# A change to a kernel

A Trainium2 kernel in raw Bass. Each change is traced through the code before it is run; then its result is given, and at the end why.

## The inputs

From the reference program:

~~~python
D_MODEL = 1024
BATCH = 1
SEQ = 512
DEPTH = 1
MEM_LEN = 256
HEAD_DIM = 64
EPS = 1e-6
A_HEADS = 6
A_PATTERNS = ((128, 1), (512, 4), (2048, 16))
N_BUCKETS = 32
REL_MAX_DIST = 2048
B_HEADS = 4
B_KEY_DIM = 64
B_VAL_DIM = 96
B_CHUNK = 64
C_HEADS = 4
N_EXPERTS = 64
TOP_K = 8
N_GROUPS = 8
TOPK_GROUPS = 4
EXPERT_HIDDEN = 256
SHARED_HIDDEN = 256
ROUTED_SCALE = 2.5
MOE_BLOCK = 128
A_WIDTH = A_HEADS * HEAD_DIM
B_QK_WIDTH = B_HEADS * B_KEY_DIM
B_WIDTH = B_HEADS * B_VAL_DIM
C_WIDTH = C_HEADS * HEAD_DIM
N_BRANCHES = 3
IN_SPLITS = (A_WIDTH, A_WIDTH, A_WIDTH, B_QK_WIDTH, B_QK_WIDTH, B_WIDTH, B_WIDTH, C_WIDTH, N_BRANCHES * D_MODEL)
IN_WIDTH = sum(IN_SPLITS)
kernel_name = 'hybrid_dilated_hgrn2_memxattn_moe_block'
_drawn_inputs = setup_inputs
def setup_inputs(seed: int = 0) -> dict:
    key = jax.random.key(seed)
    ks = jax.random.split(key, 24)
    f32 = jnp.float32
    def nrm(k, shape, scale):
        return jax.random.normal(k, shape, f32) * scale
    def gain(k, shape):
        return 1.0 + 0.02 * jax.random.normal(k, shape, f32)
    L = DEPTH
    return {
        'x': nrm(ks[0], (BATCH, SEQ, D_MODEL), 1.0),
        'mem': nrm(ks[1], (BATCH, MEM_LEN, D_MODEL), 1.0),
        'attn_norm_g': gain(ks[2], (L, D_MODEL)),
        'w_in': nrm(ks[3], (L, D_MODEL, IN_WIDTH), D_MODEL ** -0.5),
        'q_norm_a': gain(ks[4], (L, HEAD_DIM)),
        'k_norm_a': gain(ks[5], (L, HEAD_DIM)),
        'rel_bias': nrm(ks[6], (N_BUCKETS, A_HEADS), 0.1),
        'lb_logits': nrm(ks[7], (DEPTH + 1, B_QK_WIDTH), 0.5),
        'out_norm_b': gain(ks[8], (L, B_WIDTH)),
        'mem_norm_g': gain(ks[9], (L, D_MODEL)),
        'w_mem_kv': nrm(ks[10], (L, D_MODEL, 2 * C_WIDTH), D_MODEL ** -0.5),
        'q_norm_c': gain(ks[11], (L, HEAD_DIM)),
        'k_norm_c': gain(ks[12], (L, HEAD_DIM)),
        'w_branch_a': nrm(ks[13], (L, A_WIDTH, D_MODEL), A_WIDTH ** -0.5),
        'w_branch_b': nrm(ks[14], (L, B_WIDTH, D_MODEL), B_WIDTH ** -0.5),
        'w_branch_c': nrm(ks[15], (L, C_WIDTH, D_MODEL), C_WIDTH ** -0.5),
        'w_out': nrm(ks[16], (L, D_MODEL, D_MODEL), D_MODEL ** -0.5),
        'ffn_norm_g': gain(ks[17], (L, D_MODEL)),
        'w_router': nrm(ks[18], (L, D_MODEL, N_EXPERTS), D_MODEL ** -0.5),
        'router_bias': nrm(ks[19], (L, N_EXPERTS), 0.01),
        'w_exp_up': nrm(ks[20], (L, N_EXPERTS, D_MODEL, 2 * EXPERT_HIDDEN), D_MODEL ** -0.5),
        'w_exp_down': nrm(ks[21], (L, N_EXPERTS, EXPERT_HIDDEN, D_MODEL), EXPERT_HIDDEN ** -0.5),
        'w_shared_up': nrm(ks[22], (L, D_MODEL, 2 * SHARED_HIDDEN), D_MODEL ** -0.5),
        'w_shared_down': nrm(ks[23], (L, SHARED_HIDDEN, D_MODEL), SHARED_HIDDEN ** -0.5),
    }
def setup_inputs(seed=0):
    import zlib
    import numpy as np
    out = dict(_drawn_inputs(seed))
    spreads = {}
    factors = {'q_norm_a': 3.409, 'mem_norm_g': 2.954, 'q_norm_c': 3.559}
    for name, (base, spread) in spreads.items():
        noise = np.random.default_rng([zlib.crc32(name.encode()), seed]).standard_normal(out[name].shape)
        drawn = base * np.exp(spread * noise) if base else spread * noise
        out[name] = __import__('jax').numpy.asarray(drawn.astype(out[name].dtype))
    for name, factor in factors.items():
        out[name] = (out[name] * factor).astype(out[name].dtype)
    return out
~~~

## The kernel

This version passes the check below. Parts that the changes do not touch are left out, as marked.

~~~python
from contextlib import ExitStack
import numpy as np
import concourse.bass as bass
from concourse import mybir
F32 = mybir.dt.float32
F32R = mybir.dt.float32r
I32 = mybir.dt.int32
U32 = mybir.dt.uint32
ALU = mybir.AluOpType
ACT = mybir.ActivationFunctionType
AX = mybir.AxisListType
P = 128
D, T, M = 1024, 512, 256
KD, NT, NM = D // P, T // P, M // P
HD = 64
AW, BK, BV, CW = 6 * HD, 4 * HD, 4 * 96, 4 * HD
VD = 96
EPS = 1e-6
LEVELS = 7
E, FH = 64, 256
# ... lines 21 to 23 left out
SPAN = T + P
QA, KA, VA, QB, IB, OG, QC, GATES = 0, 384, 768, 1152, 1664, 2048, 2432, 2688
A_PAIRS, C_PAIRS = 3, 2
UNITS = 2 * NT
EARLY = 3 * KD - (A_PAIRS + C_PAIRS) * UNITS // 2
ROWS = 96
DMA_ENGINES = 16
# ... lines 31 to 39 stand in the diff
SETS = E // PER
TO_INT = 12582912.0
def shape_constants():
# ... lines 43 to 46 left out
    d = T - 1 - np.arange(SPAN)
# ... lines 48 to 52 left out
    last = np.where(times > 0, np.log(np.maximum(times, 1)), MASKED)
# ... lines 54 to 65 left out
def up_at(n, j, first=False):
    return j if first and n == 0 else BLOCKS * n - 1 + j
def down_at(n, last=False):
# ... lines 69 to 75 left out
def build(nc, io, out, const, u_dram, table_dram, debug=None):
    ctx = ExitStack()
    with ctx:
        def sem(name):
            return ctx.enter_context(nc.semaphore(name))
# ... lines 81 to 84 left out
        def at(offset, *shape):
            return view(arena[:, offset:offset + int(np.prod(shape))], *shape)
        def take(*shape):
            offset = top[0]
            top[0] += int(np.prod(shape))
            assert top[0] <= words, top[0]
            return offset
        square_at = take(6, P)
# ... lines 93 to 99 stand in the diff
        small = at(take(320), 320)
        x_at = take(NT, D)
        x_tok = at(x_at, NT, D)
        hT_at = take(KD, T)
        bias_at = take(6, T)
        bias = at(bias_at, 6, T)
        ring_at = take(3, KD, T)
        gates_at = take(3 * KD, T)
        gates = at(gates_at, 3 * KD, T)
        qa_at, ka_at, va_at = take(NT, AW), take(NT, AW), take(NT, AW)
# ... lines 110 to 112 left out
        ib_at, og_at = take(NT, BV), take(NT, BV)
# ... lines 114 to 118 left out
        qkT = at(qkT_at, 2, T)
        logits_at = take(2, T)
        logits, probs, probsT = at(logits_at, 2, T), at(take(2, T), 2, T), at(take(2, T), 2, T)
# ... lines 122 to 178 left out
        lo_hot = rounded("lo_hot", gates_at + 4096, NT, E, DMA_ENGINES)
        half_words = 2 * SETS * SHARE * 3 * PER
# ... lines 181 to 192 stand in the diff
        hidT = rounded("hidT", logits_at + 2048 + 768, 2, 2, 2 * ROWS)
        hid = at(qa_at, 2, FH)
        e_tanh = at(qa_at + 512, 2, FH)
        e_act = at(qa_at + 1024, 2, FH)
        most = small[:, 308:309]
        most_i = small[:, 309:310].bitcast(I32)
        rel = small[:, 312:318]
        eps = small[:, 298:299]
        ps = [ctx.enter_context(nc.psum_tensor(f"bank{n}", [P, 512], F32)) for n in range(8)]
        c_in = [sem(f"const_in{n}") for n in range(12)]
        x_in = [sem(f"x_in{t}") for t in range(NT)]
        mem_in = sem("mem_in")
        front_in = [sem(f"front_in{s}") for s in range(2)]
        front_high, front_low, front_used = map(sem, ("front_high", "front_low", "front_used"))
        f_done, f_high, f_low, gains_done, gains_out = map(sem, ("f_done", "f_high", "f_low", "gains_done", "gains_out"))
        table_out, hankel_in = sem("table_out"), sem("hankel_in")
        x_squared, x_rooted, x_normed, mem_normed = map(sem, ("x_squared", "x_rooted", "x_normed", "mem_normed"))
        unit_done, unit_out = sem("unit_done"), sem("unit_out")
        v_step = sem("v_step")
        lb_in_exp, lb_exp = sem("lb_in_exp"), sem("lb_exp")
        f_exp, f_ready, q_tanh, log_ready = map(sem, ("f_exp", "f_ready", "q_tanh", "log_ready"))
        diff_ready, expo_ready, kq_ready = map(sem, ("diff_ready", "expo_ready", "kq_ready"))
        level_done, level_taken = sem("level_done"), sem("level_taken")
        inc_done, state_ready = sem("inc_done"), sem("state_ready")
        qk_summed, qk_rooted = sem("qk_summed"), sem("qk_rooted")
        o_summed, o_rooted, og_tanh, c_summed, c_rooted = map(sem, ("o_summed", "o_rooted", "og_tanh", "c_summed", "c_rooted"))
        staged, pair_done, pair_out = map(sem, ("staged", "pair_done", "pair_out"))
        qk_done, max_ready, exp_done, pT_done, pT_out, pv_done, y_done = map(
            sem, ("qk_done", "max_ready", "exp_done", "pT_done", "pT_out", "pv_done", "y_done"))
        gate_done, gate_tanh, gate_out = map(sem, ("gate_done", "gate_tanh", "gate_out"))
        x_again, s_down_in = sem("x_again"), sem("s_down_in")
        yT_done, yT_high, yT_low, mix_done, mix_taken, mixed, mixT_high, mixT_low = map(
            sem, ("yT_done", "yT_high", "yT_low", "mix_done", "mix_taken", "mixed", "mixT_high", "mixT_low"))
        x1_done, x1_ready, x1_squared, x1_rooted, u_ready = map(sem, ("x1_done", "x1_ready", "x1_squared", "x1_rooted", "u_ready"))
        u_stored, uT_done, uT_high, uT_low, router_high, router_low = map(
            sem, ("u_stored", "uT_done", "uT_high", "uT_low", "router_high", "router_low"))
        r_done, r_tanh, r_turned, picked_ready, place_done, routed = map(sem, ("r_done", "r_tanh", "r_turned", "picked_ready", "place_done", "routed"))
        s_up, s_tanhed, s_hidden, s_hidT_done, s_hidT_out, s_down, out_ready, out_stored = map(
            sem, ("s_up", "s_tanhed", "s_hidden", "s_hidT_done", "s_hidT_out", "s_down", "out_ready", "out_stored0"))
        out_stored = [out_stored, sem("out_stored1")]
        raw_in = [sem(f"raw_in{s}") for s in range(SLOTS)]
        high_done, low_done, block_used = sem("high_done"), sem("low_done"), sem("block_used")
        place_split, hot_ready, set_done, own_ready, folded, index_ready = map(
            sem, ("place_split", "hot_ready", "set_done", "own_ready", "folded", "index_ready"))
        gather_in = [sem(f"gather_in{n}") for n in range(2)]
# ... lines 238 to 245 stand in the diff
        def block_shape(w):
            if w < G0:
# ... lines 248 to 271 left out
        def one(e):
            return slice(e, e + 1) if isinstance(e, int) else bass.ds(e, 1)
# ... lines 274 to 289 left out
        def _(sp):
# ... lines 291 to 332 left out
            with sp.Fori(0, (B0 - G0) // 2 - 1) as i:
                for q in range(2):
                    sp.wait_ge(front_low, i * 2 + (G0 + q + 1))
# ... lines 336 to 340 left out
            sp.wait_ge(max_ready, A_PAIRS * UNITS)
# ... lines 342 to 353 left out
            sp.dma_start(s_down_w[:, :, :], w_sdn).then_inc(s_down_in, 16)
            up_src = io["w_exp_up"][0].rearrange("e (p j k) n -> p e j (k n)", p=P, j=2)
            dn_src = io["w_exp_down"][0].rearrange("e (p k) n -> p e (k n)", p=P)
            def load(src, k, u):
                s = k % SLOTS
                if not isinstance(u, int) or k >= SLOTS:
                    sp.wait_ge(block_used, u + (k - SLOTS + 1))
                elif s < 4:
                    sp.wait_ge(x1_done, 2 * NT)
                elif s < 6:
# ... lines 364 to 383 stand in the diff
                    store_rows(up_at(n, j, first), u)
                if not first or n:
                    load(dn_src[:, e - 1, :], down_at(n - 1), u)
                    store_rows(down_at(n - 1), u)
            def load_pass(u0):
                for n in range(TURN):
                    load_turn(n, n, u0, True)
                with sp.Fori(1, E // TURN) as g:
                    for n in range(TURN):
                        load_turn(g * TURN + n, n, u0 + g * (BLOCKS * TURN))
                load(dn_src[:, E - 1, :], BLOCKS * TURN - 1, u0 + BLOCKS * (E - TURN))
            load_pass(0)
            sp.wait_ge(routed, 1)
            fullest = sp.value_load(most_i[0:1, 0:1], min_val=0, max_val=T)
            with sp.If(fullest > ROWS):
                with sp.Fori(1, PASSES) as r:
                    with sp.If(fullest > r * ROWS):
                        sp.wait_ge(index_ready, r + 1)
                        load_pass(r * (BLOCKS * E))
        @block.gpsimd
        def _(pool):
# ... lines 405 to 407 left out
            for n, name in enumerate(("q_norm_a", "k_norm_a", "q_norm_c", "k_norm_c")):
                for half in range(2):
                    pool.dma_start(gain_rows[16 + n:17 + n, half * HD:(half + 1) * HD], io[name]).then_inc(c_in[1], 16)
# ... lines 411 to 417 stand in the diff
            def wait_pass(semaphore, r, scale, plus):
                if isinstance(r, int):
                    pool.wait_ge(semaphore, plus)
                else:
                    pool.reg_mul(target, turn, scale)
                    pool.reg_add(target, target, plus)
                    pool.wait_ge(index_ready, 1)
                    pool.wait_ge(semaphore, target)
            def gather(e, r):
                if e >= 2:
                    wait_pass(gT_done, r, E, e - 1)
# ... lines 429 to 443 stand in the diff
                    gather(e, r)
                for e in range(E):
                    if e + 4 < E:
                        gather(e + 4, r)
# ... lines 448 to 466 stand in the diff
                return nc.scalar.activation(o, i, ACT.Copy, **kw)
            def high_block(w):
                if w >= S0:
                    act.wait_ge(*((mixed, KD) if w == S0 else (x1_done, 2 * NT)))
                elif w >= 2:
# ... lines 472 to 474 left out
            for t in range(NT):
                act.wait_ge(x_in[t], 16)
                nc.scalar.activation(xn[:, t, :], x_tok[:, t, :], ACT.Square,
                                     accum_out=small[:, t:t + 1]).then_inc(x_squared, 1)
# ... lines 479 to 486 left out
            def feature_major(f):
                act.wait_ge(f_done, f + 1)
                dst, src = (hT[0][:, f, :], ps[4 + f % 4][:, :]) if f < KD else (memT[0][:, f - KD, :], ps[4 + f % 4][:, 0:M])
                copy(dst, src, scale=gains[:, f:f + 1]).then_inc(f_high, 1)
# ... lines 491 to 493 left out
            for k in range(2):
                act.wait_ge(unit_done, k + 1)
                copy(table[0:6, k * T:min(SPAN, (k + 1) * T)], ps[k][0:6, 0:min(T, SPAN - k * T)]).then_inc(unit_out, 1)
# ... lines 497 to 530 left out
            def take_unit(kind, k):
                n = number[kind, k]
                bank = ps[n % 4]
# ... lines 534 to 544 left out
                else:
                    dst, width = token_major[kind]
# ... lines 547 to 576 left out
            nc.scalar.activation(small[:, 236:260], small[:, 212:236], ACT.Sqrt, bias=eps,
                                 scale=1.0 / HD).then_inc(c_rooted, 1)
# ... lines 579 to 591 left out
            def attention(i, dilated, last_pair=False):
                pairs = 0 if dilated else A_PAIRS
                n0 = i * UNITS + pairs * UNITS
                act.wait_ge(pair_done, i + (pairs + 1))
                copy(qkT[:, 0, :], ps[0][:, :], scale=gains[:, (16 if dilated else 18):(17 if dilated else 19)]).then_inc(pair_out, 1)
# ... lines 597 to 603 stand in the diff
                                         accum_out=small[:, 288 + j % 2:289 + j % 2]).then_inc(exp_done, 1)
                def gate_of(k):
                    gate(k, i * 4 + (pairs * 4 + EARLY + k + 1))
                def high_gates(q):
# ... lines 608 to 621 stand in the diff
                        high_gates(0)
                    elif j == 4:
                        gate_of(2)
                    elif j == 6:
                        gate_of(3)
# ... lines 627 to 648 left out
            def root_tokens(t):
                act.wait_ge(x1_ready, NT + t + 1)
                nc.scalar.activation(u_tok[:, t, :], x_tok[:, t, :], ACT.Square,
                                     accum_out=small[:, t:t + 1]).then_inc(x1_squared, 1)
# ... lines 653 to 670 left out
            for t in range(NT):
                act.wait_ge(s_up, t + 1)
                nc.scalar.activation(s_hid[:, t, :], up_bank(t)[:, 0:FH], ACT.Tanh, scale=0.5).then_inc(s_tanhed, 1)
            def shared():
                for t in range(NT):
# ... lines 676 to 679 left out
                    if t == 0:
                        high(0, 0, 0)
                    elif t == 2:
# ... lines 683 to 689 stand in the diff
                copy(high_part[k % HIGHS], raw[k % SLOTS]).then_inc(high_done, 1)
            def high_tokens(n, m):
# ... lines 692 to 695 left out
            def gate_tanh_of(n, m, used):
                act.wait_ge(block_used, used)
                nc.scalar.activation(e_tanh[0:ROWS, n % 2, :], ps[2 + 3 * (n % 2)][0:ROWS, 0:FH], ACT.Tanh,
                                     scale=0.5).then_inc(tanh_done, 1)
# ... lines 700 to 718 stand in the diff
                if ups:
                    high_tokens(n + 2, m + 2)
                if downs:
                    high(down_at(n + 1, last), u, round0)
            def expert_pass(m0, u0, rounds, between=None, r=0):
                if between:
                    between()
                else:
                    high(0, u0, rounds)
                    high(1, u0, rounds)
                high_tokens(0, m0)
                high(2, u0, rounds)
                high(3, u0, rounds)
                gate_tanh_of(0, m0, u0 + 2)
                high_tokens(1, m0 + 1)
                high(4, u0, rounds)
                for n in range(TURN):
                    expert(n, m0 + n, u0, rounds, start=n == 0)
                with act.Fori(1, E // TURN - 1) as g:
                    for n in range(TURN):
                        expert(n, m0 + (g * TURN + n), u0 + g * (BLOCKS * TURN), rounds + g * ROUNDS)
                last = E - TURN
                for n in range(TURN):
                    expert(n, m0 + (last + n), u0 + BLOCKS * last, rounds + last // TURN * ROUNDS, last=True)
                result(TURN - 1, m0 + (E - 1), u0 + BLOCKS * E)
            expert_pass(0, 0, 0, shared)
            fullest = act.value_load(most_i[0:1, 0:1], min_val=0, max_val=T)
# ... lines 746 to 750 left out
        def _(dve):
            v = nc.vector
            steps = [0]
            def then(ins):
                steps[0] += 1
                ins.then_inc(v_step, 1)
                dve.wait_ge(v_step, steps[0])
# ... lines 758 to 881 left out
            for c in range(NT - 1):
                dve.wait_ge(inc_done, c + 1)
                for b in range(2):
                    for hh in range(2):
                        rows = slice(hh * HD, (hh + 1) * HD)
# ... lines 887 to 910 left out
            def stage(i, dilated):
                q_src, k_src = (qa, ka) if dilated else (qc, kv)
                heads = 6 if dilated else 4
                roots = [(small[:, 116:140], small[:, 140:164]), (small[:, 260:276], small[:, 276:284])][not dilated]
                for which, (src, root) in enumerate(zip((q_src, k_src), roots)):
                    tiles = NM if which and not dilated else NT
                    o_v = staging[:, which, 0:tiles, :].rearrange("p t (h e) -> p t h e", e=HD)
                    for t in range(tiles):
                        s_v = src[:, t, bass.ds(i * P, P)].rearrange("p (h e) -> p h e", e=HD)
                        r_v = root[:, bass.ds(i * 2 + t * heads, 2)]
                        v.tensor_tensor(o_v[:, t], s_v, bcast(r_v.unsqueeze(2), P, 2, HD), ALU.mult).then_inc(staged, 1)
            def gate(h, which, done):
                dve.wait_ge(gate_tanh, done)
                v.tensor_scalar(gates[:, bass.ds(which, 1), :].rearrange("p a b -> p (a b)"), ps[6 + h % 2][:, :],
                                0.5, 0.5, ALU.mult, ALU.add).then_inc(gate_out, 1)
# ... lines 926 to 936 left out
            def attention(i, dilated, base, following):
                pairs = 0 if dilated else A_PAIRS
                n0 = i * UNITS + pairs * UNITS
                q_src = qa if dilated else qc
                k = [0]
                def then(ins):
                    k[0] += 1
                    ins.then_inc(v_step, 1)
                    dve.wait_ge(v_step, base + k[0])
                def low_gates(q, half):
                    dve.wait_ge(front_high, i * 2 + (pairs * 2 + G0 + EARLY // 2 + 2 + q + 1))
                    raw_part, high_part, low_part = (a[:, KD // 2 * half:KD // 2 * (half + 1), :]
                                                     for a in (raw_block(G0 + q), *split_block(G0 + q)))
                    return v.tensor_tensor(low_part, raw_part, high_part.bitcast(F32), ALU.subtract)
                def gate_of(k):
# ... lines 952 to 991 stand in the diff
            attention(A_PAIRS - 1, True, steps[0], (0, False))
            steps[0] += a_turn
            for i in range(C_PAIRS):
                assert attention(i, False, steps[0], (i + 1, False) if i + 1 < C_PAIRS else None) == c_turn
                steps[0] += c_turn
# ... lines 997 to 1006 left out
            for m in range(KD):
# ... lines 1008 to 1014 left out
                v.tensor_tensor(gates[:, KD + m, :], gates[:, KD + m, :], gates[:, 2 * KD + m, :], ALU.add).then_inc(mixed, 1)
# ... lines 1016 to 1154 left out
            def own_parts(r):
                dve.wait_ge(set_done, r + 1)
                for g, sets in ((0, 3), (3, 3), (6, 2)):
                    bank, c0 = set_bank(g)
                    src = view(bank[:, c0:c0 + sets * 144], sets, SHARE * 3, PER)
                    dst = own_part.rearrange("p k v (g e) -> p g (k v) e", e=PER)[:, g:g + sets]
                    last = v.tensor_tensor(dst, src, bcast(own[:, None, None, :], P, sets, SHARE * 3, PER), ALU.mult)
                last.then_inc(own_ready, 1)
# ... lines 1163 to 1175 stand in the diff
            def low_tokens(n, m):
                for half in range(2):
# ... lines 1178 to 1181 left out
            def hidden(n, m, e):
                bank = ps[2 + 3 * (n % 2)]
                dve.wait_ge(tanh_done, m + 1)
# ... lines 1185 to 1192 stand in the diff
                parts = hidT[:, n % 2, :, :]
                v.tensor_tensor(parts[:, 1], ps[3][:, 0:2 * ROWS], parts[:, 0].bitcast(F32), ALU.subtract).then_inc(hidT_low, 1)
                if ups:
                    low(up_at(n + 2, 0), u)
                    low(up_at(n + 2, 1), u)
                if downs:
                    hidden(n + 1, m + 1, e + 1)
                if ups:
# ... lines 1201 to 1203 left out
            def expert_pass(m0, u0, r=0):
                if isinstance(r, int):
                    split_place(0, -1.0)
                    gate_parts()
                    dve.wait_ge(u_stored, 16 * NT)
                    dve.wait_ge(uT_done, NT)
                    for t in range(NT):
                        engine_hot(t)
                    shared_hidden(0)
                    shared_hidden(1)
                    share_hot(0)
                    shared_hidden(2)
                    shared_hidden(3)
                    share_hot(1)
                    shared()
                else:
                    dve.wait_ge(block_used, r * (BLOCKS * E))
                    split_place(r, -float(ROWS))
                    for t in range(NT):
                        engine_hot(t)
                    share_hot(0)
                    share_hot(1)
                    own_parts(r)
                    read_deal(r)
                    low(0, u0)
                    low(1, u0)
                low_tokens(0, m0)
                low(2, u0)
                low(3, u0)
                hidden(0, m0, 0)
                low_tokens(1, m0 + 1)
                low(4, u0)
                for n in range(TURN):
                    expert(n, m0 + n, n, u0)
                with dve.Fori(1, E // TURN - 1) as g:
                    for n in range(TURN):
                        expert(n, m0 + (g * TURN + n), g * TURN + n, u0 + g * (BLOCKS * TURN))
                last = E - TURN
                for n in range(TURN):
                    expert(n, m0 + (last + n), last + n, u0 + BLOCKS * last, True)
            expert_pass(0, 0)
            fullest = dve.value_load(most_i[0:1, 0:1], min_val=0, max_val=T)
# ... lines 1246 to 1250 left out
        def _(pe):
            mm = nc.tensor.matmul
            tr = nc.tensor.transpose
# ... lines 1254 to 1264 left out
            def group(g, n):
                name, _, width = groups[g]
                tiles = tiles_of.get(name, NT)
                for kh in range(2):
                    pe.wait_ge(front_low, 2 * g + kh + 1)
                    weights = split_block(2 * g + kh)
                    for t in range(tiles):
                        bank = ps[(n + t) % 4]
# ... lines 1273 to 1277 left out
                        for kk in range(4):
                            k = 4 * kh + kk
                            if g == 0:
                                left, right = [w[:, kk, t * P:(t + 1) * P] for w in weights], [part[:, k, :] for part in hT]
                            else:
                                left = [part[:, k, t * P:(t + 1) * P] for part in (memT if name == "kv" else hT)]
                                right = [w[:, kk, :] for w in weights]
# ... lines 1285 to 1292 left out
            tr(ps[3][:, 0:24], gain_rows[0:24, :], ident[0:24, 0:24]).then_inc(gains_done, 1)
# ... lines 1294 to 1300 left out
            for kind, k in plan:
# ... lines 1302 to 1313 left out
                if kind == "level":
                    left, right = (kT, qT) if k == LEVELS else (kq[k % 2], kq[k % 2])
                    if k == 0:
# ... lines 1317 to 1331 stand in the diff
                    pe.wait_ge(level_taken, 4 * (LEVELS + 1))
                    for c in range(NT - 1):
                        for b in range(2):
                            last = mm(ps[4 + c][:, b * 2 * VD:(b + 1) * 2 * VD], kdT[:, b, c * P:(c + 1) * P],
# ... lines 1336 to 1338 left out
                bank = ps[n % 4]
# ... lines 1340 to 1367 left out
            def gate_step(h, kk, which, blocks):
                if kk == 0:
                    if h % 2 == 0:
                        pe.wait_ge(front_low, blocks)
# ... lines 1372 to 1381 left out
            def attention(i, dilated, last_pair=False):
                pairs = 0 if dilated else A_PAIRS
                n0 = i * UNITS + pairs * UNITS
# ... lines 1385 to 1388 left out
                def gate_steps():
                    for _ in range(fill.pop(0)):
                        k, kk = divmod(step[0], KD)
                        gate_step(k, kk, i * 4 + (pairs * 4 + EARLY + k), i * 2 + (pairs * 2 + G0 + EARLY // 2 + k // 2 + 1))
                        step[0] += 1
                pe.wait_ge(staged, (i * (2 * NT) if dilated else i * (NT + NM)) + (A_PAIRS * 2 * NT * (not dilated) + NT + k_tiles))
                for which, tiles in ((0, NT), (1, k_tiles)):
                    for t in range(tiles):
                        last = tr(ps[which][:, t * P:(t + 1) * P], staging[:, which, t, :], ident)
# ... lines 1398 to 1423 stand in the diff
                        pe.wait_ge(y_done, n0 + (j - 1))
# ... lines 1425 to 1433 stand in the diff
                attention(i, True)
            for i in range(C_PAIRS):
                attention(i, False, i == C_PAIRS - 1)
            pe.wait_ge(y_done, (A_PAIRS + C_PAIRS) * UNITS)
            pe.wait_ge(pT_out, (A_PAIRS + C_PAIRS) * UNITS)
# ... lines 1439 to 1445 left out
            for m in range(KD):
                if m % 2 == 0:
                    pe.wait_ge(front_low, B0 + m // 2 + 1)
# ... lines 1449 to 1572 left out
            def deal_sets(r):
# ... lines 1574 to 1576 left out
                else:
                    pe.wait_ge(y_ready, r * E)
                for g in range(SETS):
                    bank, c0 = set_bank(g)
# ... lines 1581 to 1584 left out
            def deal_fold(r):
# ... lines 1586 to 1589 left out
                last.then_inc(folded, 1)
            def transpose_tokens(n, m, turn):
                pe.wait_ge(gather_in[n % 2], turn * 16 + 16)
# ... lines 1593 to 1596 left out
            def up(n, m, u, first=False):
                pe.wait_ge(gT_low, m * 2 + 2)
                for j in range(2):
                    at_place = up_at(n, j, first)
                    pe.wait_ge(low_done, u + (at_place + 1))
                    both = [high_part[at_place % HIGHS], low_part[at_place % SLOTS]]
# ... lines 1603 to 1605 left out
                                        [part[:, kk, :] for part in both], k == 0, k == KD - 1)
                    last.then_inc(block_used, 1)
# ... lines 1608 to 1615 stand in the diff
                if not last_turn or n + 2 < TURN:
                    transpose_tokens(n + 2, m + 2, turn + (n + 2) // 2)
# ... lines 1618 to 1620 left out
                if not isinstance(m, int) or m >= 1:
                    pe.wait_ge(y_ready, m)
                both = [high_part[at_place % HIGHS], low_part[at_place % SLOTS]]
# ... lines 1624 to 1628 left out
            def expert_pass(m0, u0, pair0, r=0):
                if isinstance(r, int):
                    shared()
                else:
                    deal_sets(r)
                    deal_fold(r)
                transpose_tokens(0, m0, pair0)
                up(0, m0, u0, True)
                transpose_tokens(1, m0 + 1, pair0)
                for n in range(TURN):
                    expert(n, m0 + n, u0, pair0)
                with pe.Fori(1, E // TURN - 1) as g:
                    for n in range(TURN):
                        expert(n, m0 + (g * TURN + n), u0 + g * (BLOCKS * TURN), pair0 + g * (TURN // 2))
                last = E - TURN
                for n in range(TURN):
                    expert(n, m0 + (last + n), u0 + BLOCKS * last, pair0 + last // 2, True)
            expert_pass(0, 0, 0)
            fullest = pe.value_load(most_i[0:1, 0:1], min_val=0, max_val=T)
# ... lines 1648 to 1673 left out
~~~

## The check

Each version is built for the chip and then run in the instruction-level simulator with its race detector on. The run must end, and the outputs must be finite and agree with the reference within bounds. A version can fail by a data race, a semaphore race, a deadlock, NaN or inf, wrong values, a read of memory that it has not written, or a refusal by the build. The simulator fills memory that was never written with NaN and refuses most reads of bytes that still belong to an earlier tile.

## Change 1, to the kernel above

~~~diff
--- before.py
+++ after.py
@@ -31,9 +31,9 @@
 SHARE = ROWS // DMA_ENGINES
 PASSES = -(-T // ROWS)
 DEAL = 4
-TURN = 16
+TURN = 4
 BLOCKS = 3
-SLOTS, HIGHS = 16, 4
+SLOTS, HIGHS = 12, 6
 ROUNDS = BLOCKS * TURN // SLOTS
 NO_TOKEN = 4096.0
 PER = P // DMA_ENGINES
@@ -93,7 +93,6 @@
         square = at(square_at, 6, P)
         ident, flip, counting, before, ones, level = (square[:, n, :] for n in range(6))
         index = at(take(E), E).bitcast(U32)
-        late_index, early_mark = at(take(E), E).bitcast(U32), at(take(E), E)
         slot_w = at(take(E), E)
         gains = at(take(32), 32)
         lb = at(take(8), 8)
@@ -181,12 +180,11 @@
         hi_hot = [rounded(f"hi_hot{h}", o, 2 * SETS, SHARE * 3, PER)
                   for h, o in enumerate((bias_at, staging_at + 2 * D - half_words))]
         own_part = rounded("own_part", ib_at, SHARE, 3, E)
-        slot_at = ([ring_at + 2048 * n for n in (2, 3, 4, 5, 0, 1)] + [gates_at + 2048 * n for n in (0, 1, 4, 5, 2, 3)]
-                   + [ib_at, ib_at + 2048, x_at, x_at + 2048])
+        slot_at = ([ring_at + 2048 * n for n in (2, 3, 4, 5, 0, 1)] + [gates_at + 2048 * n for n in (0, 1, 4, 5, 2, 3)])
         raw = [at(o, 4, 512) for o in slot_at]
         low_part = [rounded(f"low{n}", o, 4, 512) for n, o in enumerate(slot_at)]
         high_part = [rounded(f"high{n}", o, 4, 512) for n, o in
-                     enumerate((ka_at, ka_at + 2048, hT_at, hT_at + 2048))]
+                     enumerate((ka_at, ka_at + 2048, hT_at, hT_at + 2048, ib_at, ib_at + 2048))]
         gathered = at(staging_at, 2, D)
         y_out = at(logits_at, 2, D)
         gatheredT = rounded("gatheredT", bias_at, 2, 2, KD, ROWS)
@@ -238,8 +236,7 @@
         gT_done, gT_high, gT_low = map(sem, ("gT_done", "gT_high", "gT_low"))
         tanh_done, act_ready, hid_ready, hidT_done, hidT_high, hidT_low = map(
             sem, ("tanh_done", "act_ready", "hid_ready", "hidT_done", "hidT_high", "hidT_low"))
-        y_ready = sem("y_ready")
-        added = [sem(f"added{h}") for h in range(2)]
+        y_ready, added = map(sem, ("y_ready", "added"))
         groups = [("qf", QB, 512), ("qa", QA, AW), ("ka", KA, AW), ("va", VA, AW), ("ib", IB, BV), ("og", OG, BV),
                   ("kv", None, 2 * CW), ("qc", QC, CW)]
         G0, B0, O0, S0 = 16, 28, 32, 36
@@ -364,20 +361,14 @@
                     sp.wait_ge(front_low, S0 + s - 3)
                 elif s < 10:
                     sp.wait_ge(s_up, NT)
-                elif s < 12:
+                else:
                     sp.wait_ge(set_done, 1)
-                elif s < 14:
-                    sp.wait_ge(folded, 1)
-                else:
-                    sp.wait_ge(out_stored[s - 14], 16 * NT // 2)
                 sp.dma_start(raw[s].rearrange("p k n -> p (k n)"), src).then_inc(raw_in[s], 16)
             def store_rows(k, u):
-                if isinstance(u, int) and k in (10, 13):
+                if isinstance(u, int) and k in (10, 11):
                     for t in (0, 1) if k == 10 else (2, 3):
                         sp.wait_ge(out_ready, t + 1)
                         sp.dma_start(out[0, t * P:(t + 1) * P, :], x_tok[:, t, :]).then_inc(out_stored[t // 2], 16)
-                    if k == 10:
-                        sp.wait_ge(gather_in[0], 16)
             def load_turn(e, n, u, first=False):
                 for j in range(2):
                     load(up_src[:, e, j, :], up_at(n, j, first), u)
@@ -411,7 +402,7 @@
             pool.dma_start(rel[0:32, :], io["rel_bias"]).then_inc(c_in[5], 16)
             pool.dma_start(bucket[0:33, :], const["bucket"]).then_inc(c_in[6], 16)
             pool.dma_start(out_norm, bcast(io["out_norm_b"], P, BV)).then_inc(c_in[7], 16)
-            bound, low_bound = pool.to_reg(T - 1), pool.to_reg(T // 2 - 1)
+            bound = pool.to_reg(T - 1)
             out_rows = out.rearrange("a t d -> (a t) d")
             turn = pool.alloc_register("passes_done")
             target = pool.alloc_register("wait_value")
@@ -429,15 +420,13 @@
                 pool.indirect_dma_start(gathered[0:ROWS, e % 2, :], None, u_dram,
                                         bass.IndirectOffsetOnAxis(ap=index[0:ROWS, e:e + 1], axis=0),
                                         bounds_check=bound, oob_is_err=False).then_inc(gather_in[e % 2], 16)
-            def scatter(e, h, r):
-                if h == 0:
-                    wait_pass(y_ready, r, E, e + 1)
+            def scatter(e, r):
+                wait_pass(y_ready, r, E, e + 1)
                 if not isinstance(r, int) or e >= 1:
-                    wait_pass(added[h], r, 16 * E, 16 * e)
-                rows = late_index if h else index
-                pool.indirect_dma_start(out_rows, bass.IndirectOffsetOnAxis(ap=rows[0:ROWS, e:e + 1], axis=0),
-                                        y_out[0:ROWS, e % 2, :], None, bounds_check=bound if h else low_bound,
-                                        oob_is_err=False, compute_op=ALU.add).then_inc(added[h], 16)
+                    wait_pass(added, r, 16 * E, 16 * e)
+                pool.indirect_dma_start(out_rows, bass.IndirectOffsetOnAxis(ap=index[0:ROWS, e:e + 1], axis=0),
+                                        y_out[0:ROWS, e % 2, :], None, bounds_check=bound, oob_is_err=False,
+                                        compute_op=ALU.add).then_inc(added, 16)
             def expert_pass(r):
                 wait_pass(index_ready, r, 1, 1)
                 for e in range(4):
@@ -448,19 +437,20 @@
                     if isinstance(r, int) and e == 0:
                         for h in range(2):
                             pool.wait_ge(out_stored[h], 16 * NT // 2)
-                    for h in range(2):
-                        scatter(e, h, r)
-                for h in range(2):
-                    wait_pass(added[h], r, 16 * E, 16 * E)
+                    scatter(e, r)
             pool.wait_ge(u_stored, 16 * NT)
-            expert_pass(0)
+            pool.wait_ge(routed, 1)
             pool.reg_mov(turn, 0)
             fullest = pool.value_load(most_i[0:1, 0:1], min_val=0, max_val=T)
             with pool.If(fullest > ROWS):
+                expert_pass(0)
                 with pool.Fori(1, PASSES) as r:
                     with pool.If(fullest > r * ROWS):
                         pool.reg_add(turn, turn, 1)
                         expert_pass(r)
+                        wait_pass(added, r, 16 * E, 16 * E)
+            with pool.If(fullest < ROWS + 1):
+                expert_pass(0)
         @block.scalar
         def _(act):
             def copy(o, i, **kw):
@@ -597,7 +587,7 @@
                 width = T if dilated else M
                 copy(qkT[:, 1, 0:width], ps[1][:, 0:width], scale=gains[:, (17 if dilated else 19):(18 if dilated else 20)]).then_inc(pair_out, 1)
                 def exponential(j):
-                    keys = (j % NT + 1) * P if dilated else M
+                    keys = (j // 2 + 1) * P if dilated else M
                     act.wait_ge(max_ready, n0 + (j + 1))
                     src = logits[:, j % 2, 0:keys] if dilated else ps[2 + j % 2][:, 0:keys]
                     nc.scalar.activation(probs[:, j % 2, 0:keys], src, ACT.Exp, bias=small[:, 284 + j % 2:285 + j % 2],
@@ -608,14 +598,14 @@
                     act.wait_ge(front_in[q], i * 16 + 16 * (pairs + (G0 + EARLY // 2 + 2) // 2 + 1))
                     copy(split_block(G0 + q)[0], raw_block(G0 + q)).then_inc(front_high, 1)
                 exponential(0)
+                exponential(1)
                 for j in range(UNITS):
-                    keys = (j % NT + 1) * P if dilated else M
-                    if j == 0:
-                        exponential(1)
+                    keys = (j // 2 + 1) * P if dilated else M
                     act.wait_ge(pT_done, n0 + (j + 1))
                     copy(probsT[:, j % 2, 0:keys], ps[4][:, 0:keys]).then_inc(pT_out, 1)
-                    if 0 < j < UNITS - 1:
+                    if j % 2 and j < UNITS - 1:
                         exponential(j + 1)
+                        exponential(j + 2)
                     if j == 1:
                         gate_of(1)
                     elif j == 2:
@@ -683,7 +673,10 @@
                         high(1, 0, 0)
             def high(k, u, round0):
                 if isinstance(u, int) and u + k < HIGHS:
-                    act.wait_ge(s_up, NT)
+                    if k < 4:
+                        act.wait_ge(s_up, NT)
+                    else:
+                        act.wait_ge(folded, 1)
                 else:
                     act.wait_ge(block_used, u + (k - HIGHS + 1))
                 act.wait_ge(raw_in[k % SLOTS], round0 * 16 + 16 * (k // SLOTS + 1))
@@ -700,19 +693,17 @@
             def result(n, m, used):
                 act.wait_ge(block_used, used)
                 if not isinstance(m, int) or m >= 2:
-                    for h in range(2):
-                        act.wait_ge(added[h], m * 16 - 16)
+                    act.wait_ge(added, m * 16 - 16)
                 copy(y_out[0:ROWS, n % 2, 0:512], ps[4][0:ROWS, :])
                 copy(y_out[0:ROWS, n % 2, 512:1024], ps[6][0:ROWS, :]).then_inc(y_ready, 1)
             def expert(n, m, u, round0, start=False, last=False):
                 ups, downs = not last or n + 2 < TURN, not last or n + 1 < TURN
                 act.wait_ge(hidT_done, m + 1)
                 copy(hidT[:, n % 2, 0, :], ps[3][:, 0:2 * ROWS]).then_inc(hidT_high, 1)
-                if ups:
-                    high(up_at(n + 2, 0), u, round0)
                 if not start:
                     result(n + 1, m - 1, u + (down_at(n - 1) + 1))
                 if ups:
+                    high(up_at(n + 2, 0), u, round0)
                     high(up_at(n + 2, 1), u, round0)
                 if downs:
                     gate_tanh_of(n + 1, m + 1, u + (up_at(n + 1, 1) + 1))
@@ -952,40 +943,46 @@
                     which = i * 4 + (pairs * 4 + EARLY + k)
                     gate(k, which, which + 1)
                 def maximum(j):
-                    keys = (j % NT + 1) * P if dilated else M
+                    keys = (j // 2 + 1) * P if dilated else M
                     dve.wait_ge(qk_done, n0 + (j + 1))
                     src = ps[2 + j % 2][:, 0:keys]
                     if dilated:
-                        start = (NT - 1 - j % NT) * P
-                        table_h = bias[:, bass.ds(i * 2 + j // NT, 1), start:T].rearrange("p a b -> p (a b)")
+                        start = (NT - 1 - j // 2) * P
+                        table_h = bias[:, bass.ds(i * 2 + j % 2, 1), start:T].rearrange("p a b -> p (a b)")
                         then(v.tensor_tensor(logits[:, j % 2, 0:keys], src, table_h, ALU.add))
                         src = logits[:, j % 2, 0:keys]
                     v.tensor_reduce(small[:, 284 + j % 2:285 + j % 2], src, AX.X, ALU.max, negate=True).then_inc(max_ready, 1)
                 maximum(0)
+                maximum(1)
                 for j in range(UNITS):
-                    if j + 1 < UNITS:
+                    hh, t = j % 2, j // 2
+                    if hh == 0:
+                        dve.wait_ge(exp_done, n0 + (j + 2))
+                        then(v.reciprocal(small[:, 292 + 2 * (t % 2):294 + 2 * (t % 2)], small[:, 288:290]))
+                    elif j + 2 < UNITS:
                         maximum(j + 1)
-                    if j in (2, 4, 7):
-                        gate_of((j + 1) // 2 - (j > 4))
-                    if j == 3:
-                        low_gates(0, 0)
-                    elif j == 5:
-                        low_gates(0, 1).then_inc(front_low, 1)
+                        maximum(j + 2)
                     if j == 1 and following:
                         dve.wait_ge(pair_done, i + (pairs + 1))
                         stage(*following)
-                    dve.wait_ge(exp_done, n0 + (j + 1))
-                    then(v.reciprocal(small[:, 292 + j % 2:293 + j % 2], small[:, 288 + j % 2:289 + j % 2]))
+                    elif j == 2:
+                        gate_of(1)
+                    elif j == 3:
+                        low_gates(0, 0)
+                    elif j == 5:
+                        gate_of(2)
+                        low_gates(0, 1).then_inc(front_low, 1)
+                    elif j == 7:
+                        gate_of(3)
                     dve.wait_ge(pv_done, n0 + (j + 1))
-                    dst = q_src[:, j % NT, bass.ds(i * P + (j // NT) * HD, HD)]
-                    v.tensor_scalar(dst, ps[j % 2][:, 0:HD], small[:, 292 + j % 2:293 + j % 2], None,
+                    v.tensor_scalar(q_src[:, t, bass.ds(i * P + hh * HD, HD)], ps[hh][:, 0:HD], small[:, 292 + 2 * (t % 2) + hh:293 + 2 * (t % 2) + hh], None,
                                     ALU.mult).then_inc(y_done, 1)
                 if following:
                     gate_of(4)
                 low_gates(1, 0)
                 low_gates(1, 1).then_inc(front_low, 1)
                 return k[0]
-            a_turn, c_turn = 2 * UNITS, UNITS
+            a_turn, c_turn = UNITS + UNITS // 2, UNITS // 2
             with dve.Fori(0, A_PAIRS - 1) as i:
                 assert attention(i, True, i * a_turn + steps[0], (i + 1, True)) == a_turn
             steps[0] += (A_PAIRS - 1) * a_turn
@@ -1163,13 +1160,9 @@
             def read_deal(r):
                 dve.wait_ge(folded, r + 1)
                 if not isinstance(r, int):
-                    for h in range(2):
-                        dve.wait_ge(added[h], r * (16 * E))
+                    dve.wait_ge(added, r * (16 * E))
                 v.tensor_reduce(slot_w[0:ROWS, :], ps[7][0:ROWS, E:3 * E].rearrange("p (v e) -> p e v", v=2), AX.X, ALU.add)
-                v.tensor_scalar(index[0:ROWS, :], ps[7][0:ROWS, 0:E], NO_TOKEN, None, ALU.add)
-                then(v.tensor_scalar(early_mark[0:ROWS, :], ps[7][0:ROWS, 0:E], T // 2 - NO_TOKEN, 2.0 * NO_TOKEN, ALU.is_lt, ALU.mult))
-                v.scalar_tensor_tensor(late_index[0:ROWS, :], ps[7][0:ROWS, 0:E], NO_TOKEN, early_mark[0:ROWS, :],
-                                       ALU.add, ALU.add).then_inc(index_ready, 1)
+                v.tensor_scalar(index[0:ROWS, :], ps[7][0:ROWS, 0:E], NO_TOKEN, None, ALU.add).then_inc(index_ready, 1)
             def low(k, u):
                 dve.wait_ge(high_done, u + (k + 1))
                 v.tensor_tensor(low_part[k % SLOTS], raw[k % SLOTS], high_part[k % HIGHS].bitcast(F32), ALU.subtract).then_inc(low_done, 1)
@@ -1185,8 +1178,10 @@
                 v.scalar_tensor_tensor(e_act[0:ROWS, n % 2, :], e_tanh[0:ROWS, n % 2, :], 1.0, bank[0:ROWS, 0:FH], ALU.add,
                                        ALU.mult).then_inc(act_ready, 1)
                 dve.wait_ge(act_ready, m + 1)
-                v.scalar_tensor_tensor(hid[0:ROWS, n % 2, :], e_act[0:ROWS, n % 2, :], slot_w[0:ROWS, one(e)],
-                                       bank[0:ROWS, FH:2 * FH], ALU.mult, ALU.mult).then_inc(hid_ready, 1)
+                v.scalar_tensor_tensor(hid[0:ROWS, n % 2, :].rearrange("p (k f) -> p f k", k=2),
+                                       e_act[0:ROWS, n % 2, :].rearrange("p (f k) -> p f k", k=2), slot_w[0:ROWS, one(e)],
+                                       bank[0:ROWS, FH:2 * FH].rearrange("p (f k) -> p f k", k=2), ALU.mult,
+                                       ALU.mult).then_inc(hid_ready, 1)
             def expert(n, m, e, u, last=False):
                 ups, downs = not last or n + 2 < TURN, not last or n + 1 < TURN
                 dve.wait_ge(hidT_high, m + 1)
@@ -1317,15 +1312,17 @@
                         pe.wait_ge(f_low, 2 * KD)
                     if k < LEVELS:
                         pe.wait_ge(kq_ready, k + 1)
-                    for q in range(4):
+                    for q in (0, 2):
                         if k > 0:
-                            pe.wait_ge(level_taken, 4 * (k - 1) + q + 1)
-                        rows = slice(q % 2 * HD, (q % 2 + 1) * HD)
+                            pe.wait_ge(level_taken, 4 * (k - 1) + q + 2)
                         for z in range(4):
                             b, c = z % 2, q // 2 * 2 + z // 2
-                            last = mm(ps[4 + q][:, z * P:(z + 1) * P], left[rows, b, c * P:(c + 1) * P],
-                                      right[rows, b, c * P:(c + 1) * P], start=True, stop=True)
-                        last.then_inc(level_done, 1)
+                            for hh in range(2):
+                                rows = slice(hh * HD, (hh + 1) * HD)
+                                last = mm(ps[4 + q + hh][:, z * P:(z + 1) * P], left[rows, b, c * P:(c + 1) * P],
+                                          right[rows, b, c * P:(c + 1) * P], start=True, stop=True)
+                                if z == 3:
+                                    last.then_inc(level_done, 1)
                     continue
                 if kind == "increments":
                     pe.wait_ge(unit_out, number["kdT", 1] + 1)
@@ -1398,26 +1395,27 @@
                 last.then_inc(pair_done, 1)
                 gate_steps()
                 def scores_of(j):
-                    hh, t = divmod(j, NT)
+                    t = j // 2
                     keys = (t + 1) * P if dilated else M
-                    rows = slice(hh * HD, (hh + 1) * HD)
                     if j >= 2:
-                        pe.wait_ge(max_ready if dilated else exp_done, n0 + (j - 1))
-                    mm(ps[2 + j % 2][:, 0:keys], qkT[rows, 0, t * P:(t + 1) * P], qkT[rows, 1, 0:keys], start=True,
-                       stop=True).then_inc(qk_done, 1)
+                        pe.wait_ge(exp_done, n0 + j)
+                    for c0 in range(0, keys, 2 * P):
+                        c1 = min(c0 + 2 * P, keys)
+                        for hh in range(2):
+                            rows = slice(hh * HD, (hh + 1) * HD)
+                            last = mm(ps[2 + hh][:, c0:c1], qkT[rows, 0, t * P:(t + 1) * P], qkT[rows, 1, c0:c1], start=True, stop=True)
+                            if c1 == keys:
+                                last.then_inc(qk_done, 1)
                 pe.wait_ge(pair_out, i * 2 + (2 * pairs + 2))
                 scores_of(0)
-                scores_of(1)
                 gate_steps()
                 for j in range(UNITS):
-                    hh, t = divmod(j, NT)
+                    hh, t = j % 2, j // 2
                     tiles = t + 1 if dilated else NM
                     pe.wait_ge(exp_done, n0 + (j + 1))
                     for kt in range(tiles):
-                        last = tr(ps[4][:, kt * P:(kt + 1) * P], probs[:, j % 2, kt * P:(kt + 1) * P], ident)
+                        last = tr(ps[4][:, kt * P:(kt + 1) * P], probs[:, hh, kt * P:(kt + 1) * P], ident)
                     last.then_inc(pT_done, 1)
-                    if j + 2 < UNITS:
-                        scores_of(j + 2)
                     gate_steps()
                     pe.wait_ge(pT_out, n0 + (j + 1))
                     if j >= 2:
@@ -1425,9 +1423,11 @@
                     for kt in range(tiles):
                         values = (va[:, kt, bass.ds(i * P + hh * HD, HD)] if dilated
                                   else kv[:, kt, bass.ds(i * P + (CW + hh * HD), HD)])
-                        last = mm(ps[j % 2][:, 0:HD], probsT[:, j % 2, kt * P:(kt + 1) * P], values,
+                        last = mm(ps[hh][:, 0:HD], probsT[:, hh, kt * P:(kt + 1) * P], values,
                                   start=kt == 0, stop=kt == tiles - 1)
                     last.then_inc(pv_done, 1)
+                    if hh == 0 and j + 2 < UNITS:
+                        scores_of(j + 2)
                 gate_steps()
                 pe.wait_ge(y_done, n0 + UNITS)
             with pe.Fori(0, A_PAIRS) as i:
@@ -1608,8 +1608,7 @@
             def expert(n, m, u, turn, last_turn=False):
                 pe.wait_ge(hid_ready, m + 1)
                 for f in range(2):
-                    last = tr(ps[3][:, f * ROWS:(f + 1) * ROWS], hid[0:ROWS, n % 2, :].rearrange("p (f k) -> p k f", k=2)[:, f, :],
-                              ident[0:ROWS, 0:ROWS])
+                    last = tr(ps[3][:, f * ROWS:(f + 1) * ROWS], hid[0:ROWS, n % 2, f * P:(f + 1) * P], ident[0:ROWS, 0:ROWS])
                 last.then_inc(hidT_done, 1)
                 if not last_turn or n + 1 < TURN:
                     up(n + 1, m + 1, u)
~~~

### Trace

1. The hunks, in order.
 - Constants: TURN 16 to 4, SLOTS 16 to 12, HIGHS 4 to 6.
 - Arena: `late_index` and `early_mark` go; raw slots 12 to 15 go; `high_part` gains `ib_at` and `ib_at + 2048`.
 - Semaphores: `added` becomes one.
 - sp: `load` start waits; `store_rows` acts at k in (10, 11) and no longer waits on `gather_in[0]`.
 - pool: one scatter per expert; pass 0 sits in one of two `If` blocks.
 - act: order of exponentials over heads, start wait of `high`, single `added` in `result`, order inside `expert`.
 - dve: attention regrouped by head parity; `read_deal` no longer writes `early_mark` and `late_index`; `hid` layout permuted.
 - pe: level matmuls interleaved; scores issued two at a time; `hid` transposed from contiguous halves.

2. Constants. ROUNDS = 3 * 4 // 12 = 1, so a turn of 12 blocks is one round of 12 slots and two rounds of 6 highs. An index such as `up_at(5, 1)` = 15 gives slot 3, round 1, high 3. At turn g, block 15 is absolute 12g + 15, the same slot. The counts agree.

3. Do the new highs overwrite live bytes at `ib_at`? `own_part` is there, 6*3*64 = 1152 words, and the fold reads it. Block 4 is `high(4, 0, 0)`, with u + k = 4 < 6 and k not below 4, so it meets `act.wait_ge(folded, 1)`. Block 5 is `high(up_at(2, 0), ...)` and takes the same wait. The fold, the last reader of `own_part`, is closed by that line. Blocks from 6 on wait `block_used >= k - 5`.

4. Slot 11. Its first load has e = 4, n = 0 inside the `Fori`, k = -1, u = 12 at g = 1, slot -1 % 12 = 11. The wait is `block_used >= 12 + (-1 - 12 + 1)` = 0, which holds nothing. Can it overwrite hot matrices in `gates`? sp earlier loaded k = 10 and met `sp.wait_ge(set_done, 1)` in its own order. That wait still stands before the slot 11 load, so set reads are finished.

5. `store_rows`, with real indices. In pass 0, `load_turn(n, n, 0, True)` runs for n = 0 to 3. Ups give `up_at`: n = 0: 0, 1; n = 1: 2, 3; n = 2: 5, 6; n = 3: 8, 9. The body of `down_at` is left out, but the order in `load_turn`, the gaps in `up_at` and the final index `BLOCKS * TURN - 1` fix the downs in this turn at 4, 7 and 10. So the calls with an integer u have k in {0, ..., 10}. At k = 10, `for t in (0, 1)` stores rows 0 and 1 and brings `out_stored[0]` to 32.

6. Which call has k = 11? Absolute block 11 is now the first up of expert 4. It comes from `load_turn(g * TURN + n, n, u0 + g * (BLOCKS * TURN))` in `sp.Fori(1, E // TURN)`. There k = -1 and u contains the loop register, so `isinstance(u, int)` is false. Other trips in the loop have the same register in u. The closing `load(dn_src[:, E - 1, :], BLOCKS * TURN - 1, ...)` does use k = 11, but calls `load` alone, with no `store_rows`. Later passes have register u too. Under TURN = 16 both stores had integer indices, 10 and 13; under TURN = 4 the second store is never emitted.

7. What follows? `out` rows for t = 2, 3 are not stored, and `out_stored[1]` is incremented by no printed line other than that store. `scatter` for expert 0 is preceded on pool by `for h in range(2): pool.wait_ge(out_stored[h], 16 * NT // 2)`, thus `out_stored[1] >= 32`. It stays at 0. Either `If` arm contains `expert_pass(0)`, so the wait is met for any routing.

8. Does anything release pool? No: it stands before its first scatter. By then it has issued gathers for experts 0 to 4. `added` stays at 0. act's `result` for m = 2 waits `added >= 16` and stops, `y_ready` stays at 2, and pe waits `gather_in[1] >= 48` for the gather of expert 5. sp then stalls on `block_used`. Nothing in this chain can raise `out_stored[1]`.

9. Does attention fail before that? dve issues `maximum(0)` and `maximum(1)`; pe's `scores_of(0)` gives `qk_done` 2; exponentials 0 and 1 follow. pe issues `scores_of(2)` after PV 0, with `exp_done >= n0 + 2`. dve at j = 1 runs maxima 2 and 3 once `qk_done` reaches n0 + 3 and n0 + 4, needing PV 0 only. act at j = 1 then runs exponentials 2 and 3 after `pT_done >= n0 + 2`, so both `probs` halves are read. At j = 6, 7 no further scores are asked for. No cycle in these lines.

10. Sums at `small[:, 288:290]`: can exponential 2 overwrite them before the reciprocal reads? It waits `max_ready >= n0 + 3`, raised by dve at j = 1, after the j = 0 reciprocal and its `then` wait. Dilated turns use 8 bias steps plus 4 reciprocals = 12 = `a_turn`; the others use 4 = `c_turn`. The gate fill schedule is left out, so its exact spacing is not judged.

11. Levels: for q = 0, k = 1 pe waits `level_taken >= 2` before banks 4 and 5; for q = 2 it waits 4 before banks 6 and 7. `level_done` rises in bank order. The two row groups write separate banks, which meets the Trainium skill's PSUM page on row tiles never sharing a bank at once.

12. `hid`: column k*128 + f receives product element 2f + k, and the transpose takes half f = k, which equals the old strided read. Both views have 128 x 2 elements. `index` alone feeds the gather and the scatter, with bound T - 1.

13. Weighing. The highs at `ib_at`, the first load of slot 11 and the attention order are held by waits. The missing second store does not depend on timing: pool should stop at `out_stored[1] >= 32` on every schedule, and the other engines run dry behind it. Missing rows in `out` would be wrong values too, but the run should never reach the comparison. The forecast is a hang.

Verdict before the run: it deadlocks (chance of passing: 4 in 100).

### Result

The version deadlocked.

~~~text
DeadlockException: Deadlock detected!
simulate(): machine quiescent with 30 timeline(s) still parked — deadlock:
  core 0 I-1831: parked on SemWait { wait: SyncWait { sync_type: semaphore, id: 204, ant_name: Some("out_stored1"), wait_mode: sem_ge_imm, wait_value: Some(32), wait_reg: None }, receive_overhead_ns: 8 }
  core 0 I-2757: parked on SemWait { wait: SyncWait { sync_type: semaphore, id: 238, ant_name: Some("added"), wait_mode: sem_ge_imm, wait_value: Some(16), wait_reg: None }, receive_overhead_ns: 8 }
  core 0 I-4893: parked on SemWait { wait: SyncWait { sync_type: semaphore, id: 217, ant_name: Some("high_done"), wait_mode: sem_ge_imm, wait_value: Some(15), wait_reg: None }, receive_overhead_ns: 7 }
[cut]
~~~

## Why change 1 failed

Another version passed the same check. Against the failing version:

~~~diff
--- before.py
+++ after.py
@@ -353,7 +353,7 @@
             dn_src = io["w_exp_down"][0].rearrange("e (p k) n -> p e (k n)", p=P)
             def load(src, k, u):
                 s = k % SLOTS
-                if not isinstance(u, int) or k >= SLOTS:
+                if not isinstance(u, int) or u + k >= SLOTS:
                     sp.wait_ge(block_used, u + (k - SLOTS + 1))
                 elif s < 4:
                     sp.wait_ge(x1_done, 2 * NT)
@@ -365,8 +365,8 @@
                     sp.wait_ge(set_done, 1)
                 sp.dma_start(raw[s].rearrange("p k n -> p (k n)"), src).then_inc(raw_in[s], 16)
             def store_rows(k, u):
-                if isinstance(u, int) and k in (10, 11):
-                    for t in (0, 1) if k == 10 else (2, 3):
+                if isinstance(u, int) and u + k in (10, 11):
+                    for t in (0, 1) if u + k == 10 else (2, 3):
                         sp.wait_ge(out_ready, t + 1)
                         sp.dma_start(out[0, t * P:(t + 1) * P, :], x_tok[:, t, :]).then_inc(out_stored[t // 2], 16)
             def load_turn(e, n, u, first=False):
@@ -379,7 +379,9 @@
             def load_pass(u0):
                 for n in range(TURN):
                     load_turn(n, n, u0, True)
-                with sp.Fori(1, E // TURN) as g:
+                for n in range(TURN):
+                    load_turn(TURN + n, n, u0 + BLOCKS * TURN)
+                with sp.Fori(2, E // TURN) as g:
                     for n in range(TURN):
                         load_turn(g * TURN + n, n, u0 + g * (BLOCKS * TURN))
                 load(dn_src[:, E - 1, :], BLOCKS * TURN - 1, u0 + BLOCKS * (E - TURN))
~~~

`store_rows` issues the second store only when `isinstance(u, int) and k in (10, 11)`. With `TURN = 4`, the unrolled `load_turn(n, n, 0, True)` ends at k = 10. Absolute block 11 is the first up block of expert 4. It is issued inside `sp.Fori(1, E // TURN)` with k = -1 and a register in u, so the test is false and the stores of t = 2, 3 are never emitted. `out_stored[1]` stays at 0.

Pool stops before its first scatter at `pool.wait_ge(out_stored[h], 16 * NT // 2)`, which is 32, as I-1831 shows. `added` stays at 0. `result` for m = 2 waits for 2 * 16 - 16 = 16 (I-2757). It stands before `high` of block 14, and `high_done` stays at 14 while the Vector engine wants 15 (I-4893).

The repair unrolls the second turn with integer u = 12 and tests `u + k in (10, 11)`; 12 - 1 = 11 emits the store. Testing `u + k >= SLOTS` keeps the `block_used` waits for the newly unrolled blocks 12 and up. This is a cure.

The deciding rule comes from the code: a wait needs an increment that is actually emitted. A chip would hang too, since the program contains no instruction that raises the semaphore. That is not run. In the starting kernel, `TURN = 16` gave both stores integer indices, 10 and 13.

The trace in hindsight. The forecast was right. Steps 6 and 7 decided it: k = -1 with a register u skips the store, and Pool waits for 32. Step 8 gave the chain, and the message confirms its `added` wait of 16; the printed order also yields the Vector engine's wait for `high_done` 15. Step 5 inferred `down_at` from a left-out body, and the message agrees with it. Step 3 took the fold as the last reader of `own_part` from left-out lines, and step 10 left the gate fill unjudged. The passing version keeps the regrouped attention, the highs at `ib_at` and the single `added`, so those doubts are settled for the simulator only.

To carry over. When an unroll length shrinks, list which build-time indices still reach each branch guarded by `isinstance(u, int)` and a fixed k. Then confirm that every increment behind such a guard, here the one on `out_stored[1]`, is still emitted for its waiter.
